# A change to a kernel

A Trainium2 kernel in raw Bass. Each change is traced through the code before it is run; then its result is given, and at the end why.

## The inputs

From the reference program:

~~~python
D_MODEL = 1024
BATCH = 1
SEQ = 256
DEPTH = 2
HEAD_DIM = 64
DIL_PATTERNS = ((128, 1), (512, 4), (2048, 16))
DIL_HEADS = 4
N_DIL_SUB = DIL_HEADS * len(DIL_PATTERNS)
DIL_QKV = N_DIL_SUB * HEAD_DIM
DIL_OUT = DIL_HEADS * HEAD_DIM
DIL_BLOCK = 64
WIN_HALF = 128
WIN_BLOCK = 128
WIN_Q = D_MODEL
WIN_Q_HEADS = WIN_Q // HEAD_DIM
WIN_KV_HEADS = 4
WIN_KV = WIN_KV_HEADS * HEAD_DIM
N_BRANCH = 2
SPLITS = (DIL_QKV, 2 * DIL_QKV, 3 * DIL_QKV,
          3 * DIL_QKV + WIN_Q, 3 * DIL_QKV + WIN_Q + WIN_KV, 3 * DIL_QKV + WIN_Q + 2 * WIN_KV)
IN_COLS = 3 * DIL_QKV + WIN_Q + 2 * WIN_KV + N_BRANCH * D_MODEL
N_EXPERTS = 16
CAPACITY_FACTOR = 2
D_EXPERT = 1024
RMS_EPS = 1e-6
NEG_INF = -1e30
N_MIXERS = 2
EPS = 1e-6
MEM_LEN = 256
MIX_WIDTH = D_MODEL
MEM_HEADS = 4
MEM_HEAD_DIM = 64
MEM_WIDTH = MEM_HEADS * MEM_HEAD_DIM
SEQ_WIDTH = MIX_WIDTH - MEM_WIDTH
A_HEAD_DIM = 64
A_HEADS = SEQ_WIDTH // A_HEAD_DIM
A_KV_RANK = 256
IDX_HEADS = 8
IDX_DIM = 64
Q_BLOCK = 128
def setup_inputs(seed=0):
    out = dict(first_inputs(seed))
    for name, value in second_inputs(seed + 1).items():
        if name != "x":
            out[name + "_2"] = value
    return out
def setup_inputs(seed=0):
    import zlib
    import numpy as np
    out = dict(_drawn_inputs(seed))
    spreads = {}
    factors = {'mem_norm_2': 8.0,
     'ffn_norm_2': 8.0,
     'a_kv_norm_2': 2.77,
     'b_conv_b_2': 9.134,
     'peer_u_2': 2.906,
     'b_d_skip_2': 3.565,
     'b_out_norm_2': 4.943}
    for name, (base, spread) in spreads.items():
        noise = np.random.default_rng([zlib.crc32(name.encode()), seed]).standard_normal(out[name].shape)
        drawn = base * np.exp(spread * noise) if base else spread * noise
        out[name] = __import__('jax').numpy.asarray(drawn.astype(out[name].dtype))
    for name, factor in factors.items():
        out[name] = (out[name] * factor).astype(out[name].dtype)
    return out
~~~

## The kernel

This version passes the check below. Parts that the changes do not touch are left out, as marked.

~~~python
from contextlib import ExitStack
import concourse.bass as bass
from concourse import mybir
F32 = mybir.dt.float32
U32 = mybir.dt.uint32
ALU = mybir.AluOpType
ACT = mybir.ActivationFunctionType
AX_X = mybir.AxisListType.X
P = 128
NEG = -1.0e30
LOW = -3.0e38
PF = {}
PR = {}
CO = {}
def _layout():
    at = 0
# ... lines 17 to 22 left out
    at = 0
# ... lines 24 to 28 left out
    at = 0
# ... lines 30 to 41 left out
            return (None, 0)
        raise KeyError(name)
    def put(self, name, sem, value):
        assert self.counting != (name in self), name
        assert self.counting or self[name][1] == value, name
        self[name] = (sem, value)
class Blank:
    def op(self, *a, **k):
        return self
    matmul = transpose = activation = copy = tensor_copy = tensor_tensor = tensor_scalar = op
    scalar_tensor_tensor = tensor_tensor_reduce = tensor_reduce = reciprocal = memset = op
    max = max_index = match_replace = dma_start = indirect_dma_start = then_inc = wait_ge = op
class Lane:
    def __init__(self, e, done, at, in_order):
        self.e, self.done, self.at, self.n, self.in_order, self.met = e, done, at, 0, in_order, {}
    def wait_ge(self, sem, value):
        if value > self.met.get(id(sem), 0):
            self.met[id(sem)] = value
            self.e.wait_ge(sem, value)
    def did(self, inst, *names):
        inst.then_inc(self.done, 1)
        self.n += 1
        for name in names:
            self.at.put(name, self.done, self.n)
        if self.in_order:
            self.wait_ge(self.done, self.n)
    def land(self, inst, sem, count, name=None):
        inst.then_inc(sem, 16)
        count[id(sem)] = count.get(id(sem), 0) + 16
        if name:
            self.at.put(name, sem, count[id(sem)])
class Ring:
    def __init__(self, n):
        self.order, self.held = list(range(n)), {}
    def take(self, name):
        k = self.order.pop(0)
        before, self.held[k] = self.held.get(k), name
        self.order.append(k)
        return k, before
    def keep(self, k):
        self.order.remove(k)
    def release(self, k):
        self.order.append(k)
    def release_ahead(self, k, n):
        self.order.insert(len(self.order) - n, k)
    def release_first(self, *ks):
        self.order[0:0] = ks
def program(nc, I, out):
    ctx = ExitStack()
    with ctx:
        def sb(name, shape, dt=F32):
            return ctx.enter_context(nc.sbuf_tensor(name, shape, dt))
        def sem(name):
            return ctx.enter_context(nc.semaphore(name))
        Y = sb("Y", [P, 2, 1024])
        HT = sb("HT", [P, 8, 256])
        wbuf = sb("wbuf", [P, 7, 4096])
        co = sb("co", [P, CO["all"][1]])
        pf = sb("pf", [P, PF["all"][1]])
        X = sb("X", [P, 2, 1024])
        sm = sb("sm", [P, 512])
# ... lines 103 to 108 stand in the diff
        tensor_done, vector_done, scalar_done, pool_done = (sem(n) for n in (
            "tensor_done", "vector_done", "scalar_done", "pool_done"))
        tile_landed = [sem(f"tile_landed{k}") for k in range(7)]
        rows_landed = [sem(f"rows_landed{k}") for k in range(12)]
        near_landed = [sem(f"near_landed{k}") for k in range(2)]
        table_landed = [sem(f"table_landed{k}") for k in range(2)]
        spare_landed = [sem(f"spare_landed{k}") for k in range(4)]
        landed = {n: sem(f"{n}_landed") for n in (
            "ident", "gains", "consts", "half", "x0", "x1", "rows", "router", "relin", "mem", "bias", "keys0", "keys1", "row")}
        zd_written = sem("zd_written")
        out_written = sem("out_written")
        at = Marks()
        place, shape, in_spare = {}, {}, {}
        def C(name):
            return co[:, CO[name][0]:CO[name][1]]
        ident = C("ident")
        def gain(name, c):
            return pf[:, PF[name][0] + c:PF[name][0] + c + 1]
        def B(name):
            a, b = PR[name]
            o = PR["kvn"][0]
            return bc[:, a - o:b - o]
        smU = sm[:, :].bitcast(U32)
        def small(a, n):
            return sm[:, a:a + n]
        def ps(job):
            return PS[place[job]]
        def two(a, n=None):
            return a.rearrange("p (k t) -> p k t", k=2)
        def arv(a, b, pat=None, **k):
            v = ar[:, a:b]
            return v if pat is None else v.rearrange(pat, **k)
        def in_turn(*parts):
            for steps in parts:
                yield from steps
        def drain(steps):
            for _ in steps:
                pass
        TS4 = (0, 2, 4, 6)
        HALVES = [(i, h) for i in range(2) for h in range(2)]
        rdiag, rrow, rrow_eo = Y[:, 0, 0:256].rearrange("p (i t) -> p i t", i=2), Y[:, 0, 256:512], Y[:, 0, 512:768]
        sums = small(0, 4).rearrange("p (i h) -> p i h", i=2)
        part, rstd2 = small(4, 2), small(8, 2)
        junk = arv(14592, 15104)
        def half_of(v, i, h):
            return v[:, i, 512 * h:512 * h + 512]
        QK = arv(0, 5632, "p (c t) -> p c t", c=22)
        VA = arv(5632, 7168, "p (i n) -> p i n", i=2)
        VW = arv(7168, 7680, "p (i n) -> p i n", i=2)
        GT = arv(7680, 11776, "p (c t) -> p c t", c=16)
        OAT = arv(15622, 16134, "p (c t) -> p c t", c=2)
        OAE = OAT.rearrange("p c (t e) -> p c e t", e=2)
        OBT = arv(0, 2048, "p (c t) -> p c t", c=8)
        MT = arv(2048, 4096, "p (c t) -> p c t", c=8)
        tb_dil = [arv(11776 + 512 * k, 12288 + 512 * k) for k in range(3)]
        pb_dil = [arv(7680 + 1024 * k, 8704 + 1024 * k) for k in range(4)]
        HE = HT[:, :, :].rearrange("p c (t e) -> p c e t", e=2)
        tb_win = [arv(14080 + 514 * k, 14594 + 514 * k) for k in range(3)]
        pb_win = [arv(11776, 12800), arv(12800, 13824)]
        den_dil = small(32, 8)
        nm_win, den_win, ns_win, sink8 = small(80, 32), small(112, 32), small(144, 16), small(328, 16)
# ... lines 170 to 315 left out
        aOM = Y[:, :, 768:1024]
        def half(v, i):
            return v[:, :, 128 * i:128 * i + 128]
        def mem_units(p, l, QM, tiles):
            mx, nm, den = small(208, 8), small(216, 8), small(224, 8)
            us = []
            for hp in range(2):
                for i in range(tiles):
                    scores, soft, pv = [], [], []
                    for n in range(2):
                        x = 2 * (tiles * hp + i) + n
                        scores.append((n, 0, 256, QM[64 * n:64 * n + 64, hp, 128 * i:128 * i + 128],
                                       KM[l][64 * n:64 * n + 64, hp, :]))
                        soft.append({"m": mx[:, x:x + 1], "nm": nm[:, x:x + 1], "den": den[:, x:x + 1],
                                     "parts": [(n, 0, 256, None, 256 * n)], "cols": (256 * n, 256)})
                    for k in range(2):
                        for n in range(2):
                            h = 2 * hp + n
                            pv.append((f"{p}.o", 64 * n, 128 * tiles * hp, 128 * tiles, 2 * n + k, 0,
                                       VM[l][:, k, 64 * h:64 * h + 64], k == 0, k == 1, hp))
                    x = 2 * (tiles * hp + i)
                    last = i == tiles - 1
                    us.append({"scores": scores, "soft": soft, "m": mx[:, x:x + 2], "nm": nm[:, x:x + 2],
                               "den": den[:, x:x + 2], "blk": [0, 128, 256, 384],
                               "to": range(4), "nb": 4, "pair": hp, "i": i, "ni": tiles, "pv": pv if last else [],
                               "close": [f"{p}.o"] if last and hp else []})
            return us
        mx_a, nm_a, den_a = small(16, 24), small(40, 24), small(64, 24)
        def a_units(i):
            w, us = 128 + 128 * i, []
            for hp in range(6):
                scores, soft, pv = [], [], []
                for n in range(2):
                    h = 2 * hp + n
                    x = 12 * i + h
                    scores.append((n, 0, w, aQT[64 * n:64 * n + 64, hp, 128 * i:128 * i + 128],
                                   aKT[64 * n:64 * n + 64, hp, 0:w]))
                    soft.append({"m": mx_a[:, x:x + 1], "nm": nm_a[:, x:x + 1], "den": den_a[:, x:x + 1],
                                 "parts": [(n, 0, w, aB1[hp % 2][:, n, :] if i else aB0[:, h, :], w * n)], "cols": (w * n, w),
                                 "tab": f"ma{i}.bm{hp}", "over": f"ma{i}.bm{hp}.used" if n else None})
                for k in range(1 + i):
                    for n in range(2):
                        h = 2 * hp + n
                        pv.append((f"ma{i}.os{hp // 2}", 64 * n, 128 * (hp % 2), 128, (1 + i) * n + k, 0,
                                   aVV[:, k, 64 * h:64 * h + 64], k == 0, k == i, hp))
                x = 12 * i + 2 * hp
                nb = 2 + 2 * i
                us.append({"scores": scores, "soft": soft, "m": mx_a[:, x:x + 2], "nm": nm_a[:, x:x + 2], "den": den_a[:, x:x + 2],
                           "blk": [128 * b for b in range(nb)], "to": range(nb), "nb": nb, "pair": hp, "i": 0, "ni": 1,
                           "pv": pv, "close": [f"ma{i}.os{hp // 2}"] if hp % 2 else []})
            return us
        def turned_to(u, c, m):
            to = u["to"][c:c + m]
            if len(u["pb"].shape) == 3:
                return u["pb"][:, to[0]:to[-1] + 1:to.step, :]
            return u["pb"][:, 0:128 * u["nb"] * u["ni"]].rearrange("p (b i q) -> p b i q", b=u["nb"], i=u["ni"])[
                :, to[0]:to[-1] + 1:to.step, u["i"], :]
        def block_of(u, b, i0, w):
            if len(u["pb"].shape) == 3:
                return u["pb"][:, b, :]
# ... lines 376 to 381 stand in the diff
        JK = arv(14336, 15360)
        far_rows = [arv(a, a + 2048) for a in (11264, 13312)]
        SS = arv(4352, 4864, "p (c n) -> p c n", c=4)
        CA = arv(4864, 5376, "p (h n) -> p h n", h=2)
        EQ = arv(5376, 5888)
        R2 = arv(5888, 6144)
        TS = arv(6144, 6208, "p (c n) -> p c n", c=4)
        TIU = arU[:, 6208:6272].rearrange("p (c n) -> p c n", c=4)
        TIF = arv(6272, 6336, "p (c n) -> p c n", c=4)
        BS = arv(6336, 6368, "p (h n) -> p h n", h=2)
        PO = arU[:, 6368:6400].rearrange("p (h n) -> p h n", h=2)
        PQ = arU[:, 6400:6464].rearrange("p (s h n) -> p s h n", s=2, h=2)
        PQF = arv(6464, 6528, "p (s h n) -> p s h n", s=2, h=2)
        I12 = arv(6528, 6592, "p (s h n) -> p s h n", s=2, h=2)
        bXD = arv(8192, 9728, "p (i n) -> p i n", i=2)
        bZT = arv(9728, 10496)
        bXR = arv(10496, 11806, "p (c t) -> p c t", c=10)
        bCB = arv(10496, 11008, "p (g n) -> p g n", g=2)
        bTR = arv(11008, 11776)
        bXC = arv(11806, 13086, "p (c t) -> p c t", c=10)
        bXS = arv(13086, 13854)
        bB0 = arv(13854, 14110, "p (g n) -> p g n", g=2)
        bTL = arv(14110, 14140, "p (c n) -> p c n", c=10)
        bEE = [v.rearrange("p (h n) -> p h n", h=2)
               for v in (cbuf[:, 0, 0:512], cbuf[:, 0, 512:1024], cbuf[:, 1, 1024:1536])]
        bTM = cbuf[:, 0, 1024:1536].rearrange("p (k h n) -> p k h n", k=2, h=2)
        tb_b = [cbuf[:, 0, 256:768], cbuf[:, 0, 768:1280]]
        pb_b = [[bXD[:, i, 0:512], cbuf[:, 1, 1024:1536]] for i in range(2)]
        bQM = cbuf[:, 0, 0:256].rearrange("p (c t) -> p c t", c=2)
        b_dt, b_da, b_nac, b_u1, b_u2, b_ng = (small(256 + 12 * k, 12) for k in range(6))
        b_eb = small(412, 12)
        MEM_AT = {2: 0, 4: 1}
        HEADS_AT = {19 + 2 * hp: hp for hp in range(6)}
        QUERIES_AT = {44: 0, 46: 1, 50: 2, 53: 3}
        NEAR_AT = {42: 0, 44: 1, 52: 2, 56: 3, 60: 4, 64: 5}
        def rows_of(name):
            k = place[name]
            if k > 9:
                return far_rows[k - 10]
            return wbuf[:, shape["row_tiles"][k // 2], 2048 * (k % 2):2048 * (k % 2) + 2048]
        def expert_rows(name, k):
            if name not in in_spare:
                return wtile(name)[:, k, :]
            for piece in spare[in_spare[name]]:
                n = piece.shape[1] // 1024
                if k < n:
                    return piece[:, 1024 * k:1024 * k + 1024]
                k -= n
        def wtile(name):
            k, nk, n = shape[name]
            return wbuf[:, k, 0:nk * n].rearrange("p (k n) -> p k n", k=nk)
        def sync_program(S):
            count, tiles = {}, Ring(7)
            def load_parts(name, src, nk, n):
                k, before = tiles.take(name)
                if before:
                    S.wait_ge(*at[f"{before}.used"])
                shape[name] = (k, nk, n)
                S.land(S.e.dma_start(wbuf[:, k, 0:nk * n], src), tile_landed[k], count, name)
            def load(name, W, c0, nk, n):
                load_parts(name, W[:, nk * c0:nk * (c0 + n)], nk, n)
            def load_chunk(name, W, l, g, c):
                load_parts(name, I[W][l, g, c], 4, 1024)
            def table(name, src, n, k, before):
                if before:
                    S.wait_ge(*at[f"{before}.used"])
                S.land(S.e.dma_start(cbuf[:, k, 0:n], src), table_landed[k], count, name)
            def row(name, key):
                a, b = PR[key]
                S.land(S.e.dma_start(gb, I["pr"][0:1, a:b].to_broadcast([P, b - a])), landed["row"], count, name)
            def mixer_tiles(l):
                W = I["w_in"][l]
                def tile_of(j):
                    if j == 0:
# ... lines 456 to 459 left out
                        S.land(S.e.dma_start(wbuf[:, k, 0:2048], W[:, 0:2048]), landed["half"], count, f"m{l}.w0")
                        S.land(S.e.dma_start(wbuf[:, k, 2048:4096], W[:, 2048:4096]), tile_landed[k], count, f"m{l}.w0b")
# ... lines 462 to 467 left out
                def dil_table(s):
                    table(f"m{l}.cd{s}", I["cd"][s], 768, s % 2, f"m{l}.cd{s - 2}" if s > 1 else f"m0.cw{2 + s}" if l else None)
                def win_table(t):
                    table(f"m{l}.cw{t}", I["cw"][t], 1536, t % 2, f"m{l}.cw{t - 2}" if t > 1 else f"m{l}.cd{t + 2}")
                for j in range(5):
# ... lines 473 to 478 left out
                    if (l, j) == (0, 1):
                        S.land(S.e.dma_start(bc[:, :], I["pr"][0:1, PR["kvn"][0]:PR["all"][1]].to_broadcast([P, 324])),
                               landed["rows"], count, "rows")
                        S.land(S.e.dma_start(co[:, first:], I["co"][:, first:]), landed["consts"], count, "consts")
# ... lines 483 to 491 left out
                load(f"m{l}.wa", I["w_branch_a"][l], 0, 2, 1024)
                load(f"m{l}.wb0", I["w_branch_b"][l], 0, 8, 512)
                win_table(2)
                load(f"m{l}.wb1", I["w_branch_b"][l], 512, 8, 512)
                win_table(3)
                for h in range(2):
                    load(f"m{l}.wo{h}", I["w_out"][l], 512 * h, 8, 512)
                for x in range(2):
                    tiles.release_ahead(shape[f"m{l}.sum{x}"][0], 2)
            def expert_tiles(l):
# ... lines 502 to 506 left out
                def load_spare(name, W, c, k, before):
# ... lines 508 to 511 left out
                    for piece in spare[k]:
                        n = piece.shape[1]
                        S.land(S.e.dma_start(piece, I[W][l, 0, c][:, a:a + n]), spare_landed[k], count,
# ... lines 515 to 526 left out
                for g in range(4):
                    gate_up(g)
                    if g == 1 and l:
                        S.wait_ge(*at["x1.xe3.1"])
                        S.land(S.e.dma_start(Y[:, :, :], I["mem_2"][0].rearrange("(i p) n -> p i n", p=P)),
                               landed["mem"], count, "mem.in")
                        row("row.final", "final")
                    if l and g > 1:
                        load(f"mem.w{g - 2}", I["w_mem_kv_2"][g - 2], 0, 8, 512)
# ... lines 536 to 538 left out
            first = CO["nhalf"][1]
            S.land(S.e.dma_start(X[:, 0, :], I["x"][0, 0:128, :]), landed["x0"], count, "x0")
            S.land(S.e.dma_start(co[:, 0:first], I["co"][:, 0:first]), landed["ident"], count, "ident")
            S.land(S.e.dma_start(X[:, 1, :], I["x"][0, 128:256, :]), landed["x1"], count, "x1")
            S.land(S.e.dma_start(pf[:, :], I["pf"]), landed["gains"], count, "gains")
            for l in range(2):
                mixer_tiles(l)
                S.wait_ge(*at[f"m{l}.win.pv7"])
                S.land(S.e.dma_start(ar[:, 13680:13808], I["w_router"][l]), landed["router"], count,
                       f"x{l}.wr")
                if l == 0:
                    S.wait_ge(*at["m0.t11.out"])
                    S.land(S.e.dma_start(oh, I["oh"]), landed["relin"], count)
                    S.land(S.e.dma_start(rb, I["rel_bias_2"]), landed["relin"], count, "rel.in")
                expert_tiles(l)
            W = I["a_w_in_2"][0]
            S.wait_ge(*at["zd"])
            S.wait_ge(*at["x1.tn3.4"])
            for h in range(12):
                S.land(S.e.dma_start(aB0[:, h, :], bass.AP(tensor=zd.tensor, offset=h * 65536 + 255,
                                                           ap=[[511, 128], [1, 128]])), landed["bias"], count)
            at.put("ma0.bh", landed["bias"], 192)
            S.land(S.e.dma_start(KS[0], I["sk"][0]), landed["keys0"], count, "keys0")
            def near(hp):
                for n in range(2):
                    S.land(S.e.dma_start(aB1[hp % 2][:, n, :], bass.AP(tensor=zd.tensor, offset=(2 * hp + n) * 65536 + 127,
                                                                       ap=[[511, 128], [1, 256]])), near_landed[hp % 2], count,
# ... lines 566 to 570 left out
            load("ma.ukv", I["ukv"], 0, 4, 768)
            for h in range(2):
                load(f"ma.wo{h}", I["w_o_2"][0], 512 * h, 8, 512)
# ... lines 574 to 580 left out
            def query_tile(name, j):
                load(name, I["peer_w_q_2"][0], 512 * j, 8, 512)
# ... lines 583 to 586 left out
            S.land(S.e.dma_start(KS[1], I["sk"][1]), landed["keys1"], count, "keys1")
# ... lines 588 to 600 left out
            load("b0.wo0", I["w_o_2"][1], 0, 8, 512)
# ... lines 602 to 604 left out
            W = I["b_w_in_2"][0]
            for i in range(2):
# ... lines 607 to 612 left out
                load(f"b{i}.wo1", I["w_o_2"][1], 512, 8, 512)
                for j in range(4):
                    load(f"p1{i}.wq{j}", I["peer_w_q_2"][1], 512 * j, 8, 512)
# ... lines 616 to 618 left out
            S.land(S.e.dma_start(out[0, 0:128, :], Y[:, 0, :]), out_written, count)
            for h in range(2):
                S.wait_ge(*at[f"f1.y{h}"])
                S.land(S.e.dma_start(out[0, 128:256, 512 * h:512 * h + 512], half_of(Y, 1, h)), out_written, count)
            S.wait_ge(out_written, 48)
        def tensor_program(T):
# ... lines 625 to 801 left out
            def project(l, jobs, lag):
                late = None
                for n, (job, w, kind, x, _) in enumerate(jobs):
                    done = [f"m{l}.w{w}.used"] if n + 1 == len(jobs) or jobs[n + 1][1] != w else []
                    if kind in "EM" and job not in ("q0", "q2", "q4"):
                        before, late = late, (l, job, f"w{w}", x, *done)
                        if lag:
                            part_one(*late[:4])
                        if before:
                            part_two(*before, keep=not lag)
                        if not lag:
                            part_one(*late[:4], keep=True)
                        yield
                        continue
                    if late:
                        part_two(*late, keep=not lag)
                        late = None
# ... lines 819 to 821 left out
                    if job in ("q0", "q2"):
                        yield
                        continue
                    if job == "q4":
# ... lines 826 to 834 left out
                        continue
# ... lines 836 to 840 left out
                if late:
                    part_two(*late, keep=not lag)
# ... lines 843 to 1380 left out
            def stage(l, i, after, side, rate):
                acc = [take(f"acc{l}{i}.{n}", keep=True) for n in range(2)]
                for q in range(4):
# ... lines 1384 to 1389 left out
                    for j in range(32 * q, 32 * q + 32):
# ... lines 1391 to 1399 left out
                        for n in range(2):
                            m = T.e.matmul(acc[n][:, :], DG[:, j % 4, :], rows_of(name)[:, 1024 + 512 * n:1536 + 512 * n],
# ... lines 1402 to 1421 left out
        def vector_program(V):
            def copy(o, i, *names):
                V.did(V.e.tensor_copy(o, i), *names)
            def tt(o, a, b, op, *names):
                V.did(V.e.tensor_tensor(o, a, b, op), *names)
            def ts(o, i, s1, s2, op0, op1, *names):
                if op1 is None:
                    V.did(V.e.tensor_scalar(o, i, s1, None, op0), *names)
                else:
                    V.did(V.e.tensor_scalar(o, i, s1, s2, op0, op1), *names)
# ... lines 1432 to 1512 left out
            def attend(p, units, lag, nt, after=None):
                for k in range(len(units) + lag + 1):
                    yield
                    if k < len(units):
# ... lines 1517 to 1521 left out
                        for gi, g in enumerate(u["soft"]):
                            for n, (bi, c0, w, tab, col0) in enumerate(g["parts"]):
                                V.wait_ge(*at[f"{p}.s{k}.{bi}"])
                                src = ps(f"{p}.s{k}.{bi}")[:, c0:c0 + w]
                                if tab is None:
                                    red(g["m"], src, ALU.max)
                                    continue
# ... lines 1529 to 1599 left out
            def projected(l, jobs, lag):
                late = None
                for n, (job, _, kind, _, dst) in enumerate(jobs):
                    if kind in "EM" and job not in ("q0", "q2", "q4"):
                        before, late = late, job
# ... lines 1605 to 1611 left out
                        continue
                    if late:
                        ending(l, late)
                        late = None
# ... lines 1616 to 1618 left out
                if late:
                    ending(l, late)
# ... lines 1621 to 1693 left out
            def experts(l, extra):
# ... lines 1695 to 1715 left out
                ts(mT, src, 0.0, None, ALU.is_lt, None, p + "mT")
# ... lines 1717 to 1888 left out
            def route_head(h):
                p = "rt000"
                V.wait_ge(*at[f"rt000.{h}.out"])
                for c in (2 * h, 2 * h + 1):
                    top16(TS[:, c, :], TIU[:, c, :], SS[:, c, :], R2[:, 0:128])
# ... lines 1894 to 1897 left out
                top16(BS[:, h, :], PO[:, h, :], CA[:, h, :], R2[:, 0:256])
# ... lines 1899 to 1905 left out
                for n in range(2):
                    tt(e3, PQF[:, n, h].unsqueeze(2).to_broadcast([P, 16, 16]), io, ALU.is_equal)
                    tt(e3, e3, TIF[:, 2 * h + n].unsqueeze(1).to_broadcast([P, 16, 16]), ALU.mult)
                    red(I12[:, n, h], e3, ALU.add)
                stt(I12[:, 0, h], I12[:, 0, h], 128.0, I12[:, 1, h], ALU.mult, ALU.add)
                ts(IX[:, 0, 16 * h:16 * h + 16], I12[:, 0, h], 0.0, None, ALU.add, None, f"{p}.ix{h}")
# ... lines 1912 to 1982 left out
            def root_row(p, n):
# ... lines 1984 to 1987 left out
                ts(smU[:, 425:426], z, -0.5, float(0x5f3759df), ALU.mult, ALU.add)
# ... lines 1989 to 1997 left out
            def convolve(i, cs):
                p, k0 = f"b{i}.", PF["conv"][0]
                for c in cs:
                    V.wait_ge(*at[f"{p}x{c // 4 * 4}.out"])
                    for k in range(3):
                        stt(bXC[:, c, :], bXR[:, c, k:k + 128], pf[:, k0 + 10 * k + c:k0 + 10 * k + c + 1], bXC[:, c, :],
# ... lines 2004 to 2070 left out
                        V.wait_ge(*at[f"b{i}m.o"])
                        copy(aOM[:, i, :], ps(f"b{i}m.o")[:, 0:256], f"b{i}m.o.out")
                    if n == 25:
                        tt(bTR.rearrange("p (s d) -> p s d", s=12), bXS.rearrange("p (s d) -> p s d", s=12),
                           B("dskip").unsqueeze(2).to_broadcast([P, 12, 64]), ALU.mult)
                    if n == 27:
                        V.wait_ge(*at[f"{p}ym5"])
                        for k, (c0, w) in enumerate(((0, 512), (512, 256))):
                            tt(bTR[:, c0:c0 + w], bTR[:, c0:c0 + w], ps(f"{p}y{k}")[:, 0:w], ALU.add, f"{p}y{k}.out")
                        V.wait_ge(*at[f"{p}z5.out"])
                        tt(bTR, bTR, bZT, ALU.mult, p + "tr")
                    if n == 29:
                        root_row(f"b{i}o", 768)
                    if n == 32:
                        turn_tile(f"b{i}o", i, "outn", 6)
                    if n in (35, 37):
                        half = (n - 35) // 2
                        V.wait_ge(*at[f"{p}r{half}"])
                        x = half_of(X, i, half)
                        tt(x, x, ps(f"{p}r{half}")[:, :], ALU.add, f"{p}r{half}.out")
                    yield
            def top16(v, ix, src, scratch):
                V.did(V.e.max(v[:, 0:8], src))
                V.did(V.e.max_index(ix[:, 0:8], v[:, 0:8], src))
                V.did(V.e.match_replace(scratch, v[:, 0:8], src, LOW))
                V.did(V.e.max(v[:, 8:16], scratch))
                V.did(V.e.max_index(ix[:, 8:16], v[:, 8:16], scratch))
            def gates_of(p, gi):
                total = small(16, 2)
                V.wait_ge(*at[p + ".ge"])
                red(total, gi, ALU.add)
                recip(total, total)
                tt(gi, gi, total.unsqueeze(2).to_broadcast([P, 2, 16]), ALU.mult, p + ".ga")
            def route(l, i, q):
                p = f"rt{l}{i}{q}"
                yield
                yield
                V.wait_ge(*at[p + ".out"])
                for c in range(4):
                    top16(TS[:, c, :], TIU[:, c, :], SS[:, c, :], R2[:, 0:128])
                    yield
                copy(TIF, TIU, p + ".ss")
                t4 = TS.rearrange("p (h i) n -> p h i n", i=2)
                tt(CA.rearrange("p h (a b) -> p h a b", a=16), t4[:, :, 0, :].unsqueeze(3).to_broadcast([P, 2, 16, 16]),
                   t4[:, :, 1, :].unsqueeze(2).to_broadcast([P, 2, 16, 16]), ALU.add)
                yield
                for h in range(2):
                    top16(BS[:, h, :], PO[:, h, :], CA[:, h, :], R2[:, 0:256])
                    yield
                gi = GA[:, i, 32 * q:32 * q + 32].rearrange("p (h n) -> p h n", h=2)
                tt(gi, BS, BS[:, :, 0:1].to_broadcast([P, 2, 16]), ALU.subtract, p + ".gi")
                ts(PQ[:, 0], PO, 4, None, ALU.logical_shift_right, None)
                ts(PQ[:, 1], PO, 15, None, ALU.bitwise_and, None)
                copy(PQF, PQ)
                yield
                f4 = TIF.rearrange("p (h i) n -> p h i n", i=2)
                io = C("iota")[:, 0:16].unsqueeze(1).unsqueeze(1).to_broadcast([P, 2, 16, 16])
                e4 = EQ.rearrange("p (h k a) -> p h k a", h=2, k=16)
                for n in range(2):
                    tt(e4, PQF[:, n].unsqueeze(3).to_broadcast([P, 2, 16, 16]), io, ALU.is_equal)
                    tt(e4, e4, f4[:, :, n, :].unsqueeze(2).to_broadcast([P, 2, 16, 16]), ALU.mult)
# ... lines 2132 to 2139 stand in the diff
                p = f"p1{i}"
                for n in range(38, 64):
                    if n == 39:
                        root_row(p, 1024)
                    if n == 42:
                        turn_tile(p, i, "ffn21", 8)
                    if n == 43:
                        V.wait_ge(*at["row.ffn21"])
                        tt(Y[:, i, :], Y[:, i, :], gb, ALU.mult, f"p1y{i}")
                    if n == 48:
                        routing = route(1, i, 0)
                    if n >= 48:
                        next(routing, None)
                    yield
            def stage(l, i, after, side, rate):
                for q in range(4):
                    if (l, i, q) == (1, 0, 0):
                        nxt = in_turn(route(1, 0, 1), route(1, 0, 2))
                    elif (l, i, q) != (1, 0, 1):
                        nxt = route(l, i, q + 1) if q < 3 else iter(()) if after is None else route(l, after, 0)
                    if (l, i, q) == (0, 0, 0):
                        nxt = second_head(nxt)
                    for j in range(32 * q, 32 * q + 32):
                        V.wait_ge(*at[f"g{l}{i}.{j}"])
                        u = rows_of(f"g{l}{i}.{j}")[:, 0:1024]
                        V.did(V.e.tensor_tensor_reduce(u, u, Y[:, i, :], 1.0, 0.0, ALU.mult, ALU.add, DT[:, i, j:j + 1]),
                              f"dot{l}{i}.{j}")
                        if j % 2:
                            next(nxt, None)
                            if j % 4 == 3 and not rate:
                                next(nxt, None)
                            for _ in range(rate):
                                next(side, None)
                    if (l, i, q) != (1, 0, 0):
                        drain(nxt)
                drain(side)
            def final_last():
                Yh, m = [half_of(Y, 1, h) for h in range(2)], small(426, 1)
                collect(1, 1)
                V.wait_ge(*at["row.final2"])
                tt(Yh[0], half_of(X, 1, 0), gb[:, 0:512], ALU.mult, "f1.g0")
                V.wait_ge(*at["f1.sq0"])
                ts(m, small(424, 1), 1.0 / 1024, 1e-6, ALU.mult, ALU.add)
                V.wait_ge(*at["f1.sq1"])
                ts(m, small(425, 1), 1.0 / 1024, m, ALU.mult, ALU.add, "f1.ms")
                tt(Yh[1], half_of(X, 1, 1), gb[:, 512:1024], ALU.mult, "f1.g1")
                V.wait_ge(*at["f1.r"])
                ts(Yh[0], Yh[0], small(427, 1), None, ALU.mult, None, "f1.y0")
            def final_tile(i):
                collect(1, i)
                yield
                mean_row(f"f{i}", 1024)
                yield
                r = rstd_row(f"f{i}")
                yield
                V.wait_ge(*at["row.final2"])
                stt(Y[:, i, :], X[:, i, :], r, gb, ALU.mult, ALU.mult, f"f{i}.y")
                yield
            def beside(i):
                yield from mix_b(i)
                yield from prep_tile(i)
# ... lines 2201 to 2215 left out
        def scalar_program(A):
            count = {}
# ... lines 2218 to 2301 left out
            def projected(l, jobs):
                late = None
                for n, (job, _, kind, _, dst) in enumerate(jobs):
                    if kind in "EM" and job not in ("q0", "q2", "q4"):
                        before, late = late, job
# ... lines 2307 to 2309 left out
                        continue
                    if late:
                        ending(l, late)
                        late = None
# ... lines 2314 to 2316 left out
                if late:
                    ending(l, late)
# ... lines 2319 to 2348 left out
            def rel_tables():
                for q in range(3):
# ... lines 2351 to 2356 left out
                    for h in range(4):
                        A.land(A.e.dma_start(zd[4 * q + h, :, 0:511], ar[:, 14336 + 512 * h:14336 + 512 * h + 511]),
                               zd_written, count, f"zd{q}" if h == 3 else None)
# ... lines 2360 to 2581 left out
            def mix_b(i):
                p, k0 = f"b{i}.", PF["conv"][0]
                memory = with_bufs(mem_units(f"b{i}m", 1, bQM, 1), tb_b, pb_b[i])
                def raw(c, m):
# ... lines 2586 to 2589 left out
                    for k in range(m):
                        w = pf[:, k0 + 30 + c + k:k0 + 31 + c + k]
# ... lines 2592 to 2727 left out
                A.wait_ge(*at["f1.g1"])
                A.wait_ge(*at["f1.r"])
                act(half_of(Y, 1, 1), half_of(Y, 1, 1), ACT.Copy, "f1.y1", scale=small(427, 1))
            def final_tile(i):
                A.wait_ge(*at[f"acc1{i}.1.out"])
                square_row(f"f{i}", X[:, i, :], Y[:, i, :])
                yield
                root_row(f"f{i}")
                yield
            def beside(i):
                yield from mix_b(i)
                yield from prep_tile(i)
            for l in range(2):
                mixer(l)
                experts(l, memory() if l else rel_tables())
            row_sums()
            mix_a()
            prep_first()
            stage(0, 0, 1, other_half(), 1)
            stage(0, 1, None, beside(0), 1)
            stage(1, 0, None, beside(1), 1)
            stage(1, 1, None, final_tile(0), 1)
            final_last()
        def pool_program(G):
            count, rows = {}, Ring(12)
            rows.order = [0, 1, 2, 3, 10, 4, 5, 11]
            rows.held = dict(enumerate(shape["rows"]))
            def power(mean, root, src, dst):
                G.wait_ge(*at[mean])
                G.did(G.e.tensor_tensor(dst, src, C("nhalf")[:, 0:src.shape[1]], ALU.pow), root)
            def weight_sums(l):
                jobs = seven(l)
                for n, (job, w, a) in enumerate(jobs):
                    p = f"m{l}.{job}"
                    held = shape[f"m{l}.sum{n // 2}"][1] if n < 3 else None
                    if held:
                        G.wait_ge(*at[held + ".used"])
                    if n > 2:
                        G.wait_ge(*at[f"m{l}.{jobs[n - 3][0]}.ps"])
                    G.wait_ge(*at[f"m{l}.{w}"])
                    v, s = quarters(wtile(f"m{l}.{w}"), a), sums_of(l, n % 3)
                    G.did(G.e.tensor_tensor(s[:, 0], v[1][0], v[1][1], ALU.add))
                    G.did(G.e.tensor_tensor(s[:, 1], s[:, 0], v[0][0], ALU.subtract))
                    G.did(G.e.tensor_tensor(s[:, 2], v[0][0], v[1][0], ALU.subtract))
                    G.did(G.e.tensor_tensor(s[:, 3], v[0][1], s[:, 1], ALU.subtract), p + ".sum")
            def powers(p, cols=rstd2):
                for i in range(2):
                    power(f"{p}.ms{i}", f"{p}.r{i}", cols[:, i:i + 1], cols[:, i:i + 1])
            def masked(i, hp, v):
                G.did(G.e.tensor_tensor(v, v, aSC[i].unsqueeze(1).to_broadcast([P, 2, 128 + 128 * i]), ALU.add), f"ma{i}.bm{hp}")
            def gather(l, i):
                for j in range(128):
                    if (l, i, j) == (0, 0, 90):
                        for k in (10, 11):
                            rows.keep(k)
                        rows.release_first(6, 7)
                    if (l, i) == (0, 0) and j in (0, 16):
                        G.wait_ge(*at[f"rt000.ix{j // 16}"])
                    elif j % 32 == 0:
                        G.wait_ge(*at[f"rt{l}{i}{j // 32}.ix"])
                    name = f"g{l}{i}.{j}"
# ... lines 2789 to 2797 stand in the diff
                        G.wait_ge(*at["ma1.mask"])
                        masked(1, hp, aB1[hp % 2])
            G.wait_ge(*at["ident"])
            for l in range(2):
                powers(f"m{l}")
                weight_sums(l)
                powers(f"x{l}")
            powers("mem")
            powers("ma")
            for i in range(2):
                power(f"fin.ms{i}", f"fin.r{i}", small(12 + i, 1), small(14 + i, 1))
            power("mc0.ms", "mc0.r", rstd2[:, 0:1], rstd2[:, 0:1])
            for hp in range(6):
                G.wait_ge(*at["ma0.bh"])
                G.wait_ge(*at["ma0.mask"])
                masked(0, hp, aB0[:, 2 * hp:2 * hp + 2, :])
            power("p0.ms0", "p0.r0", rstd2[:, 0:1], rstd2[:, 0:1])
            power("mc1.ms", "mc1.r", rstd2[:, 1:2], rstd2[:, 1:2])
            for l in range(2):
                for i in range(2):
                    gather(l, i)
            power("f1.ms", "f1.r", small(426, 1), small(427, 1))
        def with_bufs(units, tbuf, pbuf):
            for k, u in enumerate(units):
                u["tb"], u["pb"], u["before"] = tbuf[k % len(tbuf)], pbuf[u["pair"] % len(pbuf)], u["pair"] - len(pbuf)
            return units
        for lane, run in ((None, sync_program), (pool_done, pool_program), (tensor_done, tensor_program),
                          (vector_done, vector_program), (scalar_done, scalar_program)):
            run(Lane(Blank(), lane, at, False))
        at.counting = False
        block = ctx.enter_context(nc.Block())
        @block.sync
        def _(e):
            sync_program(Lane(e, None, at, False))
        @block.gpsimd
        def _(e):
            pool_program(Lane(e, pool_done, at, True))
        @block.scalar
        def _(e):
            scalar_program(Lane(e, scalar_done, at, True))
        @block.vector
        def _(e):
            vector_program(Lane(e, vector_done, at, True))
        @block.tensor
        def _(e):
            tensor_program(Lane(e, tensor_done, at, False))
def _constants():
    import numpy as np
    f = np.float32
    p = np.arange(128)[:, None]
    dist = p - np.arange(384)[None, :] + 128
    ad = np.abs(dist).astype(f)
    def slopes(n):
        return (2.0 ** (-8.0 * np.arange(1, n + 1) / n)).astype(f)
    sd, sw = slopes(12), slopes(16)
    even = np.concatenate([np.arange(0, 256, 2), np.arange(1, 256, 2)])
    apart = even[:, None] - even[None, :]
    masks = [np.abs(apart) <= 64, apart % 4 == 0, apart % 16 == 0]
    cd = np.zeros((4, 128, 768), f)
    for s in range(4):
# ... lines 2858 to 2881 left out
    put("causal", np.concatenate([np.where(k <= p + 128 * i, 0.0, NEG) for i in range(2)], axis=1))
# ... lines 2883 to 2886 left out
def _arrays(inputs):
# ... lines 2888 to 2892 left out
    def tiles(w, *widths):
# ... lines 2894 to 2899 left out
        return np.concatenate(parts, axis=1)
# ... lines 2901 to 2904 left out
    order = [h ^ 1 if h > 3 else h for h in range(12)]
    qk = w[:, :, :1536].reshape(2, 1024, 2, 12, 64)[:, :, :, order].reshape(2, 1024, 1536)
    w = np.concatenate([qk, w[:, :, 1536:2304], qw, w[:, :, 3328:]], axis=2)
# ... lines 2908 to 2928 left out
    a["pf"] = np.ascontiguousarray(np.concatenate(pf, axis=1))
# ... lines 2930 to 2936 left out
    a["puv"] = np.ascontiguousarray(np.concatenate([g["peer_u_2"], g["peer_v_2"]], axis=2)).reshape(32768, 2048)
    return a
def kernel(**inputs):
# ... lines 2940 to 2943 left out
    arrays, I = {}, {}
    for name, v in _arrays(inputs).items():
        arrays[f"in_{name}"] = v
        I[name] = nc.dram_tensor(f"in_{name}", v.shape, mybir.dt.from_np(v.dtype), kind="ExternalInput").ap()
    out = nc.dram_tensor("out_0", (1, 256, 1024), F32, kind="ExternalOutput").ap()
    program(nc, I, out)
    r = run_bass_kernel_spmd(nc, [arrays], core_ids=[0])
    return r.results[0]["out_0"]
~~~

## The check

Each version is built for the chip and then run in the instruction-level simulator with its race detector on. The run must end, and the outputs must be finite and agree with the reference within bounds. A version can fail by a data race, a semaphore race, a deadlock, NaN or inf, wrong values, a read of memory that it has not written, or a refusal by the build. The simulator fills memory that was never written with NaN and refuses most reads of bytes that still belong to an earlier tile. The race detector takes semaphore waits and drains, with what follows from them, as order. Queue order serves between TensorE's matmuls and transposes, except in the row-tile case below; on another engine it does not order a compute instruction's write after an earlier compute instruction's read, whatever the distance. It also counts as data races, when nothing orders them, two engines on one PSUM bank and 32-partition quadrant, reads included; two matmuls from different row tiles of one tiling mode into one bank and quadrant; and two Pool instructions in which different Q7 cores both read or both write the same 16 partitions, the cores being counted from each operand's start partition. A wait on an engine's compute instruction covers its earlier compute instructions. Most reads of SBUF or PSUM bytes last written under another tensor's name are refused, padding included.

## Change 1, to the kernel above

~~~diff
--- before.py
+++ after.py
@@ -103,6 +103,7 @@
         cbuf = sb("cbuf", [P, 2, 1536])
         ar = sb("ar", [P, 16384])
         bc = sb("bc", [P, 324])
+        near_ix = sb("near_ix", [P, 128])
         arU = ar[:, :].bitcast(U32)
         PS = [ctx.enter_context(nc.psum_tensor(f"ps{i}", [P, 512], F32)) for i in range(8)]
         zd = nc.dram_tensor("zd", (12, 128, 512), F32, kind="Internal").ap()
@@ -376,6 +377,7 @@
             a = 128 * (u["ni"] * b + i0)
             return u["pb"][:, a:a + w]
         GA = arv(6656, 6912, "p (i n) -> p i n", i=2)
+        NX = near_ix[:, :].bitcast(U32)
         IX = arU[:, 6912:7168].rearrange("p (i n) -> p i n", i=2)
         DT = arv(7168, 7424, "p (i n) -> p i n", i=2)
         DG = arv(7424, 7936, "p (k n) -> p k n", k=4)
@@ -2132,8 +2134,18 @@
                     red(I12[:, n], e4, ALU.add)
                     yield
                 stt(I12[:, 0], I12[:, 0], 128.0, I12[:, 1], ALU.mult, ALU.add)
-                ts(IX[:, i, 32 * q:32 * q + 32].rearrange("p (h n) -> p h n", h=2), I12[:, 0], float(l * 16384), None,
-                   ALU.add, None, p + ".ix")
+                ix = IX[:, i, 32 * q:32 * q + 32].rearrange("p (h n) -> p h n", h=2)
+                if (l, i) == (1, 1):
+                    far = R2[:, 0:32].rearrange("p (h n) -> p h n", h=2)
+                    ts(far, I12[:, 1], 24.0, 65536.0, ALU.is_lt, ALU.mult)
+                    tt(I12[:, 1], I12[:, 0], far, ALU.add)
+                    ts(ix, I12[:, 1], 16384.0, None, ALU.add, None)
+                    ts(far, far, -1.0, 65536.0, ALU.mult, ALU.add)
+                    tt(I12[:, 1], I12[:, 0], far, ALU.add)
+                    ts(NX[:, 32 * q:32 * q + 32].rearrange("p (h n) -> p h n", h=2), I12[:, 1], 16384.0, None, ALU.add, None,
+                       p + ".ix")
+                else:
+                    ts(ix, I12[:, 0], float(l * 16384), None, ALU.add, None, p + ".ix")
                 gates_of(p, gi)
                 yield
             def prep_tile(i):
@@ -2789,9 +2801,19 @@
                     k, before = rows.take(name)
                     G.wait_ge(*at[f"{before}.used"])
                     place[name] = k
-                    G.land(G.e.indirect_dma_start(
-                        out=rows_of(name), out_offset=None, in_=I["puv"],
-                        in_offset=bass.IndirectOffsetOnAxis(ap=IX[:, i, j:j + 1], axis=0)), rows_landed[k], count, name)
+                    if (l, i) == (1, 1):
+                        G.land(G.e.indirect_dma_start(
+                            out=rows_of(name), out_offset=None, in_=I["puv"],
+                            in_offset=bass.IndirectOffsetOnAxis(ap=IX[:, i, j:j + 1], axis=0),
+                            bounds_check=32767, oob_is_err=False), rows_landed[k], count)
+                        G.land(G.e.indirect_dma_start(
+                            out=rows_of(name), out_offset=None, in_=I["puv"],
+                            in_offset=bass.IndirectOffsetOnAxis(ap=NX[:, j:j + 1], axis=0),
+                            bounds_check=32767, oob_is_err=False), rows_landed[k], count, name)
+                    else:
+                        G.land(G.e.indirect_dma_start(
+                            out=rows_of(name), out_offset=None, in_=I["puv"],
+                            in_offset=bass.IndirectOffsetOnAxis(ap=IX[:, i, j:j + 1], axis=0)), rows_landed[k], count, name)
                     if (l, i) == (0, 0) and j in NEAR_AT:
                         hp = NEAR_AT[j]
                         G.wait_ge(*at[f"ma1.bh{hp}"])
~~~

### Trace

1. Hunks, in diff order.
   - New SBUF tensor `near_ix` [P,128] F32, 512 bytes per partition.
   - `NX`, a U32 view of all of `near_ix`.
   - In Vector `route`, the single `ts(IX...)` becomes seven instructions when `(l, i) == (1, 1)`. They use `R2[:, 0:32]`, `I12`, `IX` and `NX`, and the mark `p + ".ix"` moves to the `NX` write.
   - In Pool `gather`, when `(l, i) == (1, 1)`, one indirect DMA becomes two. Both write `rows_of(name)` and both increment `rows_landed[k]`, with `bounds_check=32767, oob_is_err=False`. Only the second puts the mark `name`.

2. Space. The growth is 512 bytes per partition. The widths of `co` and `pf` depend on `_layout`, whose lines are left out, so a total cannot be formed. Nothing printed shows an overflow.

3. Arithmetic of the two index sets. After `stt(I12[:, 0], I12[:, 0], 128.0, I12[:, 1], ...)`, `I12[:,0]` is 128a+b in 0..16383, and `I12[:,1]` still holds b in 0..127. `far` = (b<24)·65536.
   - With b = 5, a = 3: the sum is 389, far is 65536, and IX is 389+65536+16384 = 82309, above 32767, so the first DMA skips that partition. Then far becomes 65536·(-1)+65536 = 0, and NX is 16773, in bounds.
   - With b = 100, a = 127: the sum is 16356 and IX is 32740, in bounds. far becomes 65536, and NX is 98276, so the second DMA skips it.
   - The largest legal index is 16383+16384 = 32767, and `puv` has 32768 rows, so the bound does not cut off a real row.
   - All values stay below 2^24, where the Trainium skill says VectorE's fp32 arithmetic on integers is exact. Each partition is therefore fetched by exactly one DMA of the pair, and the indices are right.

4. Can the reuse of `I12[:,1]` or `R2` destroy something? `I12[:,1]` is overwritten by the `tt` only after `ts(far, I12[:, 1], 24.0, ...)` has read it, and later steps read `I12[:,0]`. `R2` is the `match_replace` scratch of `top16`, whose last use in this route comes before the `EQ` section. The Vector lane has `in_order` True, and `did` ends in `self.wait_ge(self.done, self.n)`, so each added instruction follows the completion of the previous one. `far`, `I12[:,k]`, `ix` and the `NX` slice are all [P,2,16]. This closes on that wait.

5. Who writes `near_ix` before Pool reads it? Route (1,1,q) writes columns 32q..32q+31. Pool reads column j after `G.wait_ge(*at[f"rt{l}{i}{j // 32}.ix"])` when `j % 32 == 0`. For j = 0, 32 and 96 the marks are rt110, rt111 and rt113. The mark sits on the `NX` write, which follows the `ix` write on the same lane, so one wait covers both indices. No column is rewritten later: the tensor serves only (1,1). The operands are SBUF, and the index dtype is U32 as for `IX`. This closes.

6. Semaphore counts. `land` without a name still does `count[id(sem)] = count.get(id(sem), 0) + 16`, so the pair adds 32 and the mark `name` takes the value after both. If `rows_landed[0]` stood at c before a trip, the mark is c+32. The Trainium skill warns that two DMAs sharing a semaphore make intermediate values meaningless. Here the first lacks a mark, so no printed consumer waits at c+16; Vector's `V.wait_ge(*at[f"g{l}{i}.{j}"])` asks for c+32, which needs all of both increments. `count` follows the same arithmetic in the counting pass and the real one, so the assertion in `Marks.put` holds. No semaphore race is found.

7. Slots and their earlier owners. At (0,0,90) `rows.keep` removes 10 and 11 and `release_first(6, 7)` adds two, so the ring holds eight slots, 0..7. In the (1,1) loop trip 0 takes some slot k, trip 8 takes it again, and trip 127 is the sixteenth use of its slot. Each trip runs `G.wait_ge(*at[f"{before}.used"])` first, so both new DMAs follow the last reads of the previous row in that slot. That ordering is sound for each DMA against the old owner.

8. The two DMAs against each other. Does anything order them? Both have `out=rows_of(name)`, the same 128 partitions by 2048 columns of `wbuf`. For slot k = 1 that is columns 2048..4095 of tile `row_tiles[0]`. Between the first `G.land(...)` and the second there is no `wait_ge`. `land` only attaches `inst.then_inc(sem, 16)`; unlike `did`, it never waits even on an `in_order` lane. Issue from the same Pool queue is no order: the Trainium skill's DMA page says two DMAs through the same engine are not ordered, nothing orders DMAs across the 16 engines, and the only ordering available is the completion semaphore. The only wait on that semaphore comes later, on the consumers, and covers both DMAs at once.

9. Does the complementary split save it? On data, yes: step 3 shows that the partitions actually transferred are disjoint, so memory would end right whichever DMA finishes first. The destination operands, however, name identical bytes in both instructions, and which partitions are skipped depends on index values at run time. A detector that takes an access as the operand's extent sees two unordered writes of the same 8 KiB in each of 128 partitions, on all 128 trips. A detector that recorded only transferred rows would see none. The printed lines give no order, only disjoint data, so a conflict is the likelier reading. The passing code has no such pair: `near` and the `aB0` loads write different slices, and every other gather writes a slot once between waits.

10. Remaining places. Could skipped partitions leave stale data or NaN? Each partition is written by one of the two DMAs, and the destination already holds older `wbuf` rows under the same tensor name, so there is no unwritten read. Deadlock: the added instructions wait only on their own lane, and no mark moved across engines, so no cycle appears. The other three gathers, (0,0), (0,1) and (1,0), keep their single DMA through the `else`.

11. Weighing. Indices, marks, counts and slot reuse all close. What stays open is the pair of unordered writes into `rows_of(name)`, first met at g11.0 and repeated on every trip. It is present on every schedule, because no wait exists between them. The doubt is only whether the skipped rows count as written. The forecast is a data race between the two indirect DMAs of one row tile, with a pass as the alternative if only transferred rows are counted.

Verdict before the run: it fails with a data race (chance of passing: 27 in 100).

### Result

The version failed with a data race.

~~~text
RaceCondition: Single-core race (core 0)
WRITE(wbuf) without proper synchronization with prior op WRITE(wbuf) that updates rows_landed0 to 784, but this WRITE only waited on rows_landed0 >= 768. Both are SDMA packets (numbered per (queue, engine) ring, over the whole run, in the order their producers registered them): prior is packets on SWDGE queue 0 (qPoolDynamic) engines 0,1,2,3,4,5,6,7,8,9,10,11,12,13,14,15 (#384 on engine 0); current is packets on SWDGE queue 0 (qPoolDynamic) engines 0,1,2,3,4,5,6,7,8,9,10,11,12,13,14,15 (#385 on engine 0): same ring (engine 0), but no packet from #384 up to (not including) #385 carries DMB or W [cut]
Prior Instruction I-2485 :  PL DMACopy out=[dt.float32@wbuf_set+20480:[[28672, 128], [1, 2048]]] in=[dt.float32@in_puv_set:[[2048, 32768], [1, 2048]], dt.uint32@ar_set+7040:[[16384, 128], [1, 1]], R[Pool_val_32767_2483]] queue=qPoolDynamic mode=Copy oob_is_err=False cce_op=AluOpType.bypass single_packet=False ant_dge_precooked=False  update:S[rows_landed0]+=16
Current Instruction I-2488 :  PL DMACopy out=[dt.float32@wbuf_set+20480:[[28672, 128], [1, 2048]]] in=[dt.float32@in_puv_set:[[2048, 32768], [1, 2048]], dt.uint32@near_ix_set:[[128, 128], [1, 1]], R[Pool_val_32767_2486]] queue=qPoolDynamic mode=Copy oob_is_err=False cce_op=AluOpType.bypass single_packet=False ant_dge_precooked=False  update:S[rows_landed0]+=16
~~~

## Trying a fix

Step 8 found it: I-2485 (`IX`) raises `rows_landed0` from 768 to 784, and I-2488 (`NX`) writes the same `wbuf` extent knowing only 768. The second gather must first wait for its partner's full increment, 784 here, on every (1,1) trip.

~~~diff
--- before.py
+++ after.py
@@ -2807,4 +2807,5 @@
                             in_offset=bass.IndirectOffsetOnAxis(ap=IX[:, i, j:j + 1], axis=0),
                             bounds_check=32767, oob_is_err=False), rows_landed[k], count)
+                        G.wait_ge(rows_landed[k], count[id(rows_landed[k])])
                         G.land(G.e.indirect_dma_start(
                             out=rows_of(name), out_offset=None, in_=I["puv"],
~~~

`land` has already raised `count`, so the wait asks for 784 at the reported pair and orders the second write. The second increment follows the wait, and marks and totals are unchanged. The first gather depends on nothing after the wait, so no cycle appears. The remaining risk is a hidden fault in skipped rows or in the new index arithmetic, which the stopped run never compared; both looked sound in the trace. Chance of passing: 88 in 100.

The patched version passed the check.

The pass bears out the forecast: one wait orders the pair, and neither hidden risk it named, skipped rows or the new index arithmetic, failed the check. The patched version was not run on a chip. The patch orders the reported pair and keeps both gathers. It gives up their overlap, and Pool also issues nothing further until the first has landed. The printed lines show no other pair to mend.

## Why change 1 failed

The Trainium skill's DMA page gives the rule: sharing an engine and a queue does not order two writes, and the issuing engine has to wait for the earlier DMA's full completion count. Before the change, one gather per use of a slot, issued after the `.used` wait, needed no such wait. By the index arithmetic real writes would be disjoint on a chip if out-of-bounds rows are skipped; that was not run.

The trace in hindsight. Step 8 decided it.

Step 1 is false where it says the single `ts` "becomes seven instructions". The branch has six: `ts` far, `tt`, `ts` ix, `ts` far, `tt`, `ts` NX.

Step 9 left open, as a guess about the detector, whether only transferred rows count. The message settles it: the full destination is reported although the index ranges are complementary. Step 11's first meeting at g11.0 is confirmed: slot 0 has 16 earlier gathers in each of (0,0), (0,1) and (1,0), and 48 increments of 16 give 768. The patched version showed no second fault. Step 2 could form no total from the left-out `_layout`; both versions got past the build.

To carry over. When two DMAs name the same destination bytes, check that something orders the second after the first one's completion before the second is issued, such as a wait for the first one's full completion count, made by the issuing engine or reached through another engine's wait. For gathers into SBUF such as these two, this check asks for it even where index masks make the transferred rows disjoint, because it takes the whole destination operand as written.
